# A change to a kernel

A Trainium2 kernel in Tile for eight cores. Each change is traced through the code before it is run; then its result is given, and at the end why.

## The inputs

From the reference program:

~~~python
D_MODEL = 1024
BATCH = 1
SEQ = 512
DEPTH = 2
CHUNK = 64
N_MIXERS = 2
EPS = 1e-6
SSD_EXPAND = 2
SSD_D_INNER = SSD_EXPAND * D_MODEL
SSD_HEAD_DIM = 64
SSD_N_HEADS = SSD_D_INNER // SSD_HEAD_DIM
SSD_N_GROUPS = 8
SSD_HEADS_PER_GROUP = SSD_N_HEADS // SSD_N_GROUPS
SSD_D_STATE = 128
SSD_CONV_W = 4
SSD_BC_DIM = SSD_N_GROUPS * SSD_D_STATE
SSD_CONV_DIM = SSD_D_INNER + 2 * SSD_BC_DIM
SSD_IN_DIM = SSD_D_INNER + SSD_CONV_DIM + SSD_N_HEADS
SC_WIDTH = D_MODEL
SC_CONV_W = 3
FFN_HIDDEN = 2816
FFN_CONV_W = 3
N_SSD_LAYERS = (DEPTH + 1) // 2
N_SC_LAYERS = DEPTH // 2
kernel_name = "hybrid_ssd_shortconv_convffn_sandwich"
_drawn_inputs = setup_float32
def setup_float32(seed: int = 0) -> dict:
    key = jax.random.key(0)
    ks = jax.random.split(key, 20)
    f32 = jnp.float32
    nrm = lambda k, shape, s: jax.random.normal(k, shape, f32) * s
    x = jax.random.normal(ks[0], (BATCH, SEQ, D_MODEL), f32)
    gains = lambda k: 1.0 + nrm(k, (DEPTH, D_MODEL), 0.02)
    dt0 = jnp.exp(jax.random.uniform(ks[8], (N_SSD_LAYERS, SSD_N_HEADS), f32,
                                     np.float32(np.log(1e-3)), np.float32(np.log(1e-1))))
    return {
        "x": x,
        "mix_pre_g": gains(ks[1]),
        "mix_post_g": gains(ks[2]),
        "ffn_pre_g": gains(ks[3]),
        "ffn_post_g": gains(ks[4]),
        "ssd_w_in": nrm(ks[5], (N_SSD_LAYERS, D_MODEL, SSD_IN_DIM), D_MODEL ** -0.5),
        "ssd_conv_w": nrm(ks[6], (N_SSD_LAYERS, SSD_CONV_W, SSD_CONV_DIM), SSD_CONV_W ** -0.5),
        "ssd_conv_b": nrm(ks[7], (N_SSD_LAYERS, SSD_CONV_DIM), 0.01),
        "ssd_dt_bias": dt0 + jnp.log(-jnp.expm1(-dt0)),
        "ssd_A_log": jnp.log(jax.random.uniform(ks[9], (N_SSD_LAYERS, SSD_N_HEADS), f32, 1.0, 16.0)),
        "ssd_D": 1.0 + nrm(ks[10], (N_SSD_LAYERS, SSD_N_HEADS), 0.1),
        "ssd_norm_w": 1.0 + nrm(ks[11], (N_SSD_LAYERS, SSD_D_INNER), 0.02),
        "ssd_w_out": nrm(ks[12], (N_SSD_LAYERS, SSD_D_INNER, D_MODEL), SSD_D_INNER ** -0.5),
        "sc_w_in": nrm(ks[13], (N_SC_LAYERS, D_MODEL, 3 * SC_WIDTH), D_MODEL ** -0.5),
        "sc_conv_w": nrm(ks[14], (N_SC_LAYERS, SC_CONV_W, SC_WIDTH), SC_CONV_W ** -0.5),
        "sc_w_out": nrm(ks[15], (N_SC_LAYERS, SC_WIDTH, D_MODEL), SC_WIDTH ** -0.5),
        "ffn_w_up": nrm(ks[16], (DEPTH, D_MODEL, 2 * FFN_HIDDEN), D_MODEL ** -0.5),
        "ffn_conv_w": nrm(ks[17], (DEPTH, FFN_CONV_W, FFN_HIDDEN), FFN_CONV_W ** -0.5),
        "ffn_conv_b": nrm(ks[18], (DEPTH, FFN_HIDDEN), 0.01),
        "ffn_w_down": nrm(ks[19], (DEPTH, FFN_HIDDEN, D_MODEL), FFN_HIDDEN ** -0.5),
    }
def setup_float32(seed=0):
    import zlib
    import numpy as np
    out = dict(_drawn_inputs(seed))
    spreads = {}
    factors = {'ffn_post_g': 3.155, 'ssd_conv_b': 3.454, 'ffn_conv_b': 6.286}
    for name, (base, spread) in spreads.items():
        noise = np.random.default_rng([zlib.crc32(name.encode()), seed]).standard_normal(out[name].shape)
        drawn = base * np.exp(spread * noise) if base else spread * noise
        out[name] = __import__('jax').numpy.asarray(drawn.astype(out[name].dtype))
    for name, factor in factors.items():
        out[name] = (out[name] * factor).astype(out[name].dtype)
    return out
def setup_inputs():
    return {k: jnp.asarray(v).astype(jnp.bfloat16) for k, v in setup_float32(0).items()}
~~~

## The kernel

This version passes the check below.

~~~python
import concourse.bass as bass
from concourse import mybir
from concourse.masks import make_identity
A = mybir.AluOpType
F = mybir.ActivationFunctionType
BF = mybir.dt.bfloat16
F32 = mybir.dt.float32
ALL = ("core_a", "core_b", "hbm")
RG = [list(range(8))]
EPS = 1e-6
NJ = 4
T = 128
D = 1024
def input_shard_spec():
    return {
        "ssd_w_out": (None, ALL, None),
        "ffn_w_down": (None, ALL, None),
        "sc_w_out": (None, ALL, None),
        "ssd_norm_w": (None, ALL),
        "sc_conv_w": (None, None, ALL),
        "ffn_conv_w": (None, None, ALL),
        "ffn_conv_b": (None, ALL),
        "ssd_dt_bias": (None, ALL),
        "ssd_A_log": (None, ALL),
        "ssd_D": (None, ALL),
    }
def kernel(tc, ins, outs):
    from contextlib import ExitStack
    with ExitStack() as ctx:
        _Kernel(tc, ins, outs, ctx).build()
class _Kernel:
    def __init__(self, tc, ins, outs, ctx):
        self.tc, self.nc, self.ins, self.out = tc, tc.nc, ins, outs[0]
        self.ctx = ctx
        pool = lambda name, bufs, **k: ctx.enter_context(tc.tile_pool(name=name, bufs=bufs, **k))
        self.const = pool("const", 1)
        self.work = pool("work", 2)
        self.small = pool("small", 2)
        self.ps = pool("ps", 2, space=bass.MemoryType.PSUM)
        self.ps1 = pool("ps1", 1, space=bass.MemoryType.PSUM)
    def c(self, name, shape, dt=BF):
        return self.const.tile(shape, dt, name=name)
    def w(self, tag, shape, dt=BF):
        return self.work.tile(shape, dt, name=tag, tag=tag)
    def s(self, tag, shape, dt=F32):
        return self.small.tile(shape, dt, name=tag, tag=tag)
    def p(self, tag, shape, dt=F32):
        return (self.ps if tag in ("u2", "dn") else self.ps1).tile(shape, dt, name="ps_" + tag, tag=tag)
    def constants(self):
        nc = self.nc
        self.ident = self.c("ident", [128, 128])
        make_identity(nc, self.ident[:])
        self.ident4 = self.c("ident4", [4, 4], F32)
        nc.vector.tensor_copy(self.ident4[:], self.ident[0:4, 0:4])
        self.tri = self.c("tri", [128, 128])
        nc.gpsimd.memset(self.tri[:], 1.0)
        nc.gpsimd.affine_select(out=self.tri[:], in_=self.tri[:], compare_op=A.is_ge, fill=0.0, base=0,
                                pattern=[[1, 128]], channel_multiplier=-1)
        self.ones = self.c("ones", [128, 128])
        nc.gpsimd.memset(self.ones[:], 1.0)
        self.epst = self.c("epst", [128, 1], F32)
        nc.vector.memset(self.epst[:], EPS)
        self.sel = self.c("sel", [128, 16])
        with nc.allow_low_precision("0/1 selection matrix, exact"):
            nc.vector.tensor_reduce(out=self.sel[:], in_=self.ident[:].rearrange("p (s t) -> p t s", s=8),
                                    axis=mybir.AxisListType.X, op=A.add)
        self.eps2 = self.c("eps2", [128, 1], F32)
        nc.vector.memset(self.eps2[:], EPS * EPS)
        self.sele = self.c("sele", [128, 16])
        nc.vector.tensor_scalar(self.sele[:], self.sel[:], EPS * D / 2048, None, A.mult)
        self.selc = self.c("selc", [32, 16])
        nc.vector.tensor_tensor(self.selc[:], self.ident[0:32, 0:16], self.ident[0:32, 16:32], A.add)
    def loads(self):
        nc, ins = self.nc, self.ins
        pid = nc.sync.partition_id()
        def ld(out, in_):
            return nc.sync.dma_start(out=out, in_=in_)
        later = self.later = []
        cw, cb = ins["ssd_conv_w"], ins["ssd_conv_b"]
        x = ins["x"]
        self.xo = self.c("xo", [64, D])
        xs = x[0].rearrange("(j t) d -> j t d", j=NJ)[:, bass.ds(pid * 16, 16), :]
        ld(self.xo[:], xs)
        self.pr0 = self.c("pr0", [2, D])
        ld(self.pr0[:], ins["mix_pre_g"][:, :])
        wi = ins["ssd_w_in"][0].rearrange("(k p) c -> p k c", p=128)
        self.wx = self.c("wx", [128, 8, 256])
        self.wb = self.c("wb", [128, 8, 128])
        self.wc = self.c("wc", [128, 8, 128])
        self.wz = self.c("wz", [128, 8, 256])
        self.wdt = self.c("wdt", [128, 8, 32])
        ld(self.wdt[:], wi[:, :, 6144:6176])
        ld(self.wx[:], wi[:, :, bass.ds(pid * 256 + 2048, 256)])
        self.hp = self.c("hp", [128, 3, 4])
        self.prow = self.c("prow", [32, D])
        prow = self.prow
        nc.vector.memset(prow[:], 0.0)
        self.brow = self.c("brow", [128, 512])
        nc.vector.memset(self.brow[:], 0.0)
        ld(self.hp[:, 0, :], ins["ssd_dt_bias"][0:1, :].to_broadcast([128, 4]))
        ld(self.hp[:, 1, :], ins["ssd_A_log"][0:1, :].to_broadcast([128, 4]))
        ld(self.wb[:], wi[:, :, bass.ds(pid * 128 + 4096, 128)])
        ld(self.brow[0:1, 0:256], cb[:, bass.ds(pid * 256, 256)])
        ld(self.brow[0:1, 256:384], cb[:, bass.ds(pid * 128 + 2048, 128)])
        ld(self.brow[0:1, 384:512], cb[:, bass.ds(pid * 128 + 3072, 128)])
        ld(self.wc[:, 0:4, :], wi[:, 0:4, bass.ds(pid * 128 + 5120, 128)])
        ld(self.hp[:, 2, :], ins["ssd_D"][0:1, :].to_broadcast([128, 4]))
        pa = nc.gpsimd.partition_id()
        la = lambda out, in_: nc.gpsimd.dma_start(out=out, in_=in_)
        la(prow[8:12, 0:256], cw[0, :, bass.ds(pa * 256, 256)])
        la(prow[8:12, 256:384], cw[0, :, bass.ds(pa * 128 + 2048, 128)])
        la(prow[8:12, 384:512], cw[0, :, bass.ds(pa * 128 + 3072, 128)])
        def add(out, in_):
            later.append(lambda: ld(out, in_))
        add(self.wc[:, 4:8, :], wi[:, 4:8, bass.ds(pid * 128 + 5120, 128)])
        for k in (0, 4):
            add(self.wz[:, k:k + 4, :], wi[:, k:k + 4, bass.ds(pid * 256, 256)])
        add(prow[13:14, 0:256], ins["ssd_norm_w"][0:1, :])
        for i, n in enumerate(("mix_pre_g", "mix_post_g", "ffn_pre_g", "ffn_post_g")):
            add(prow[2 * i:2 * i + 2, :], ins[n][:, :])
        add(prow[14:17, 0:128], ins["sc_conv_w"][0, :, :])
        add(prow[17:23, 0:352], ins["ffn_conv_w"][:, :, :].rearrange("l t i -> (l t) i"))
        add(prow[23:25, 0:352], ins["ffn_conv_b"][:, :])
        self.wo = self.c("wo", [128, 2, D])
        for b in range(2):
            add(self.wo[:, b, :], ins["ssd_w_out"][0, b * 128:b * 128 + 128, :])
        self.wg, self.wv, self.wd = [], [], []
        self.wsc = self.c("wsc", [128, 8, 3, 128])
        self.wso = self.c("wso", [128, D])
        for l in range(2):
            up = ins["ffn_w_up"][l].rearrange("(k p) c -> p k c", p=128)
            dn = ins["ffn_w_down"][l]
            g = self.c(f"wg{l}", [128, 8, 384])
            v = self.c(f"wv{l}", [128, 8, 384])
            d = self.c(f"wd{l}", [128, 3, D])
            nc.gpsimd.memset(g[:, :, 352:384], 0.0)
            nc.gpsimd.memset(v[:, :, 352:384], 0.0)
            for t, o in ((g, 0), (v, 2816)):
                for k in range(0, 8, 2):
                    add(t[:, k:k + 2, 0:352], up[:, k:k + 2, bass.ds(pid * 352 + o, 352)])
            for b, n in enumerate((128, 128, 96)):
                add(d[0:n, b, :], dn[b * 128:b * 128 + n, :])
            self.wg.append(g)
            self.wv.append(v)
            self.wd.append(d)
            if l == 0:
                ws = ins["sc_w_in"][0].rearrange("(k p) c -> p k c", p=128)
                for i in range(3):
                    for k in (0, 4):
                        add(self.wsc[:, k:k + 4, i, :], ws[:, k:k + 4, bass.ds(pid * 128 + i * 1024, 128)])
                add(self.wso[:], ins["sc_w_out"][0])
    def fetch(self, n, after=True):
        for _ in range(n):
            if self.later:
                i = self.later.pop(0)()
                if after:
                    self.tc.add_manual_dep(
                        i.ins, self.mark.ins.name,
                        mybir.DependencyInfo(mybir.DependencyClass.Sync, mybir.DependencyReason.DATA),
                        reason="pace the weight loads")
    def own_tokens(self):
        with self.tc.high_priority(offset=5000):
            px = self.first_norm()
        self.res = []
        for j in range(NJ):
            q = self.c(f"res{j}", [128, 8, 16], F32)
            self.nc.vector.tensor_copy(q[:], px[:, :, 16 * j:16 * j + 16])
            self.res.append(q)
    def first_norm(self):
        nc = self.nc
        px = self.p("u1", [128, 8, 64], BF)
        for k in range(8):
            nc.tensor.transpose(px[:, k, :], self.xo[:, k * 128:(k + 1) * 128], self.ident[0:64, 0:64])
        pg = self.p("u2", [128, 8, 2], BF)
        for k in range(8):
            nc.tensor.transpose(pg[:, k, :], self.pr0[:, k * 128:(k + 1) * 128], self.ident[0:2, 0:2])
        sq = self.w("sgs", [128, 8, 64])
        nc.scalar.activation(sq[:], px[:], F.Square)
        ss = self.p("ch", [128, 64])[:]
        for k in range(8):
            nc.tensor.matmul(ss, self.ones[:], sq[:, k, :], start=k == 0, stop=k == 7)
        self.warm(4)
        g0 = self.c("g0", [128, 8], F32)
        nc.vector.tensor_copy(g0[:], pg[:, :, 0])
        xg = self.w("sgl", [128, 8, 64], F32)
        nc.vector.tensor_tensor(xg[:], px[:], g0[:].unsqueeze(2).to_broadcast([128, 8, 64]), A.mult)
        r = self.rstd(ss, D, [128, 64], "r0")
        obs = []
        for j in range(NJ):
            ob = self.s(f"ob0{j}", [128, 8, 16], BF)
            t = slice(16 * j, 16 * j + 16)
            i = nc.vector.tensor_tensor(ob[:], xg[:, :, t], r[:, t].unsqueeze(1).to_broadcast([128, 8, 16]), A.mult)
            obs.append(ob)
            if j < 2:
                self.gather(0, j, ob)
            if j == 1:
                self.mark = self.mark0 = i
                self.fetch(1)
        pdt = self.p("sm", [16, 4, 32])
        for j in range(NJ):
            for k in range(8):
                self.mark = nc.tensor.matmul(pdt[:, j, :], obs[j][:, k, :], self.wdt[:, k, :], start=k == 0, stop=k == 7)
        dsnd = self.c("dsnd", [16, 4, 32], F32)
        nc.scalar.copy(dsnd[:], pdt[:])
        cc, sem = self.cc, self.cc.sems[40]
        inc = cc.remote_dma_broadcast_einops(self.dtr[:], dsnd[:], remote_sem=sem,
                                             rearrange="R t j (S h) -> S (R t) j h", sizes={"S": 8, "R": 8})
        cc.wait_inc(sem, inc, acquire=[self.dtr[:]])
        for j in range(2, NJ):
            self.gather(0, j, obs[j])
        return px
    def warm(self, n, tag="cv"):
        scr = self.p(tag, [128, 512])
        for _ in range(n):
            self.nc.tensor.matmul(scr[:].rearrange("p (h l) -> p h l", h=4), self.ident[:],
                                  self.tri[:].unsqueeze(1).to_broadcast([128, 4, 128]), start=True, stop=True)
    def conv_params(self):
        nc = self.nc
        pt = self.p("u2", [128, 4, 32], BF)
        for k in range(4):
            nc.tensor.transpose(pt[:, k, :], self.prow[:, k * 128:(k + 1) * 128], self.ident[0:32, 0:32])
        self.cwt = self.c("cwt", [128, 4, 4], F32)
        nc.vector.tensor_copy(self.cwt[:], pt[:, :, 8:12])
        self.dg = self.c("dg", [128, 16, 128])
        for b in range(4):
            for t in range(4):
                if b == 3:
                    nc.scalar.activation(self.dg[:, 4 * b + t, :], self.ident[:], F.Copy, scale=self.cwt[:, b, t:t + 1])
                else:
                    nc.vector.tensor_scalar(self.dg[:, 4 * b + t, :], self.ident[:], self.cwt[:, b, t:t + 1], None, A.mult)
    def params(self):
        nc = self.nc
        pt = self.p("u2", [128, 8, 32], BF)
        for k in range(8):
            nc.tensor.transpose(pt[:, k, :], self.prow[:, k * 128:(k + 1) * 128], self.ident[0:32, 0:32])
        self.prm = self.c("prm", [128, 8, 32], F32)
        nc.vector.tensor_copy(self.prm[:], pt[:])
        prm = self.prm
        self.g_post = [prm[:, :, 2], prm[:, :, 6], prm[:, :, 3], prm[:, :, 7]]
        self.g_next = [prm[:, :, 4], prm[:, :, 1], prm[:, :, 5], None]
        for b in range(2):
            nc.vector.tensor_scalar(self.wo[:, b, :], self.wo[:, b, :], prm[:, b, 13:14], None, A.mult)
    def rstd(self, ss, n, shape, tag, eps=None):
        nc = self.nc
        l = self.s(tag + "l", shape)
        nc.scalar.activation(l[:], ss, F.Ln, bias=(eps or self.epst)[:], scale=1.0 / n)
        r = self.s(tag + "r", shape)
        nc.scalar.activation(r[:], l[:], F.Exp, scale=-0.5)
        return r
    def gather(self, s, j, ob):
        cc, hr = self.cc, self.hr[s, j]
        sem = cc.sems[16 + s * NJ + j]
        inc = cc.remote_dma_broadcast_einops(hr[:], ob[:].rearrange("p k t -> p (k t)"), remote_sem=sem,
                                             repeat="R p f -> S p R f")
        cc.wait_inc(sem, inc, acquire=[hr[:]])
        hv = hr[:].rearrange("p r (k t) -> p r k t", k=8)
        self.h[s, j] = lambda k: hv[:, :, k, :]
    def dt_all(self):
        nc = self.nc
        nega = self.c("nega", [128, 4], F32)
        self.tc.add_manual_dep(
            nc.scalar.activation(nega[:], self.hp[:, 1, :], F.Exp).ins, self.mark0.ins.name,
            mybir.DependencyInfo(mybir.DependencyClass.Sync, mybir.DependencyReason.DATA), reason="after the first sends")
        nc.vector.tensor_scalar(nega[:], nega[:], -1.0, None, A.mult)
        b44 = lambda v: v.unsqueeze(1).to_broadcast([128, 4, 4])
        sh = [128, 4, 4]
        v = self.c("dtv", sh, F32)
        nc.vector.tensor_tensor(v[:], self.dtr[:], b44(self.hp[:, 0, :]), A.add)
        e = self.c("dte", sh, F32)
        nc.scalar.activation(e[:], v[:], F.Abs)
        nc.scalar.activation(e[:], e[:], F.Exp, scale=-1.0)
        nc.scalar.activation(e[:], e[:], F.Ln, bias=1.0)
        self.dt = self.c("dt", sh, F32)
        nc.vector.scalar_tensor_tensor(self.dt[:], v[:], 0.0, e[:], A.max, A.add)
        a = self.c("dta", sh, F32)
        nc.vector.tensor_tensor(a[:], self.dt[:], b44(nega[:]), A.mult)
        ab = self.ab = self.c("dtab", [128, 2, 16])
        af = a[:].rearrange("p j h -> p (j h)")
        nc.vector.tensor_copy(ab[:, 0, :], af)
        nc.vector.tensor_tensor(ab[:, 1, :], af, ab[:, 0, :], A.subtract)
        pd = self.p("sm", [128, 3, 16])
        for i in range(2):
            nc.tensor.matmul(pd[:, 1, :], self.tri[:], ab[:, i, :], start=i == 0, stop=i == 1)
        for i in range(2):
            nc.tensor.matmul(pd[:, 2, :], self.ones[:], ab[:, i, :], start=i == 0, stop=i == 1)
        nacs = self.nacs = self.c("nacs", [128, 16], F32)
        nc.vector.tensor_scalar(nacs[:], pd[:, 1, :], -1.0, None, A.mult)
        acs = self.c("acsb", [128, 2, 16])
        nc.vector.tensor_copy(acs[:, 0, :], pd[:, 1, :])
        nc.vector.tensor_tensor(acs[:, 1, :], pd[:, 1, :], acs[:, 0, :], A.subtract)
        pt = self.p("u2", [32, 128], BF)
        nc.tensor.transpose(pt[:], acs[:].rearrange("p i c -> p (i c)"), self.ident[:])
        self.acst = self.c("acst", [32, 128])
        nc.vector.tensor_copy(self.acst[:], pt[:])
        self.dec = self.c("dec", [128, 16], F32)
        nc.vector.tensor_tensor(self.dec[:], pd[:, 2, :], nacs[:], A.add)
        nc.scalar.activation(self.dec[:], self.dec[:], F.Exp)
        self.etot = self.c("etot", [128, 16], F32)
        nc.scalar.activation(self.etot[:], pd[:, 2, :], F.Exp)
    def skip(self):
        nc = self.nc
        self.dch = self.c("dch", [128, 2], F32)
        hd = self.hp[:, 2, :].rearrange("p (b e) -> p e b", e=2)
        for e in range(2):
            nc.vector.tensor_copy(self.dch[64 * e:64 * e + 64, :], hd[64 * e:64 * e + 64, e, :])
        self.dgd = self.c("dgd", [128, 2, 128])
        for b in range(2):
            nc.vector.tensor_scalar(self.dgd[:, b, :], self.ident[:], self.dch[:, b:b + 1], None, A.mult)
    def decay(self, j):
        nc = self.nc
        rb = self.p("dn", [128, 4, 128])
        for hd in range(4):
            c = 4 * j + hd
            nc.tensor.matmul(rb[:, hd, :], self.selc[:, c:c + 1].to_broadcast([32, 128]), self.acst[:], start=hd == 0,
                             stop=True, skip_group_check=True)
        et = None
        if j > 0:
            et = self.c(f"et{j}", [128, 4, 128])
            nc.scalar.activation(et[:], rb[:], F.Exp)
        lf = self.w("sgl", [128, 4, 128], F32)
        nc.vector.tensor_tensor(lf[:], rb[:], self.nacs[:, 4 * j:4 * j + 4].unsqueeze(2).to_broadcast([128, 4, 128]), A.add)
        nc.vector.tensor_scalar(lf[:], lf[:], 0.0, None, A.min)
        lt = self.c(f"lt{j}", [128, 4, 128])
        nc.scalar.activation(lt[:], lf[:], F.Exp)
        self.ssd[j] = (et, lt)
    def sigmoid(self, src, shape, tag):
        nc = self.nc
        n = shape[1]
        e = self.w("sge", [128, 4, 128])[:, 0:n, :]
        nc.scalar.activation(e, src, F.Exp, scale=-1.0)
        nc.vector.tensor_scalar(e, e, 1e18, None, A.min)
        l = self.w("sgl", [128, 4, 128], F32)[:, 0:n, :]
        nc.scalar.activation(l, e, F.Ln, bias=1.0)
        sg = self.w("sgs", [128, 4, 128])[:, 0:n, :]
        nc.scalar.activation(sg, l, F.Exp, scale=-1.0)
        return sg
    def conv(self, out, buf, src, taps, w, bias):
        nc = self.nc
        for b in range(src.shape[1]):
            nc.scalar.activation(out[:, b, :], src[:, b, :], F.Identity, scale=w(b, taps - 1),
                                 bias=0.0 if bias is None else bias(b))
        for b in range(src.shape[1]):
            for t in range(taps - 1):
                nc.vector.scalar_tensor_tensor(out[:, b, :], buf[:, b, t:t + T], w(b, t), out[:, b, :], A.mult, A.add)
    def padded(self, key, j, blocks, pad):
        nc = self.nc
        t = self.w(f"pad{key}", [128, blocks, pad + T])
        if j == 0:
            nc.gpsimd.memset(t[:, :, 0:pad], 0.0)
        else:
            nc.gpsimd.tensor_copy(t[:, :, 0:pad], self.prev[key][:, :, T:T + pad])
        self.prev[key] = t
        return t
    def in_proj(self, dst, wt, h):
        for k in range(8):
            self.mark = self.nc.tensor.matmul(dst, wt(k), h(k), start=k == 0, stop=k == 7)
    def ssd_x(self, j):
        nc = self.nc
        h = self.h[0, j]
        pa = self.p("ch" if j == 1 else "u1", [128, 4, 128])
        for b, wt in enumerate((self.wx[:, :, 0:128], self.wx[:, :, 128:256], self.wb[:], self.wc[:])):
            self.in_proj(pa[:, b, :], lambda k: wt[:, k, :], h)
        xb = self.padded("ssd", j, 4, 3)
        nc.scalar.copy(xb[:, :, 3:], pa[:])
        self.mid.setdefault((0, j), {})["xb"] = xb
    def ssd_z(self, j):
        nc = self.nc
        pz = self.p("u2", [128, 2, 128])
        for b in range(2):
            self.in_proj(pz[:, b, :], lambda k: self.wz[:, k, b * 128:b * 128 + 128], self.h[0, j])
            if b == 0:
                yield
        zs = self.sigmoid(pz[:], [128, 2, 128], "sz")
        zg = self.w("zg", [128, 2, 128])
        nc.vector.tensor_tensor(zg[:], pz[:], zs, A.mult)
        self.mid.setdefault((0, j), {})["zg"] = zg
        yield
    def ssd_conv(self, j):
        nc, xb = self.nc, self.mid[0, j]["xb"]
        cv = self.p("cv", [128, 4, 128])
        for b in range(4):
            for t in range(4):
                nc.tensor.matmul(cv[:, b, :], self.dg[:, 4 * b + t, :], xb[:, b, t:t + T], start=t == 0, stop=False)
            nc.tensor.matmul(cv[:, b, :], self.brow[:, b * 128:b * 128 + 128], self.ones[:], start=False, stop=True)
        sg = self.sigmoid(cv[:], [128, 4, 128], "sx")
        xs = self.w("xs", [128, 4, 128])
        nc.vector.tensor_tensor(xs[:], cv[:], sg, A.mult)
        self.mid[0, j]["xs"] = xs
    def ssd_b(self, j):
        nc, m = self.nc, self.mid[0, j]
        et, lt = self.ssd[j]
        xs = m["xs"]
        sm = m["sm"] = self.p("sm", [128, 400])
        cb = sm[:, 0:128]
        nc.tensor.matmul(cb, xs[:, 2, :], xs[:, 3, :], start=True, stop=True)
        tr = self.p("u2", [128, 3, 128], BF)
        for b in range(3):
            nc.tensor.transpose(tr[:, b, :], xs[:, b, :], self.ident[:])
        xdt = m["xdt"] = self.w("xdt", [128, 4, 64])
        nc.vector.tensor_tensor(xdt[:], tr[:, 0:2, :].rearrange("p b (e q) -> p (b e) q", e=2),
                                self.dt[:, j, :].unsqueeze(2).to_broadcast([128, 4, 64]), A.mult)
        cm = self.w("cbm", [128, 128])
        nc.vector.tensor_tensor(cm[:], cb, self.tri[:], A.mult)
        pl = m["pl"] = self.w("pl", [128, 4, 128])
        nc.vector.tensor_tensor(pl[:], lt[:], cm[:].unsqueeze(1).to_broadcast([128, 4, 128]), A.mult)
        if j > 0:
            ct = m["ct"] = self.w("ct", [128, 4, 128])
            nc.vector.tensor_tensor(ct[:], et[:], xs[:, 3:4, :].to_broadcast([128, 4, 128]), A.mult)
        if 0 < j < NJ - 1:
            sd = m["sd"] = self.w("stated", [128, 4, 64], F32)
            nc.gpsimd.tensor_tensor(sd[:], self.state[:],
                                    self.etot[:, 4 * j:4 * j + 4].unsqueeze(2).to_broadcast([128, 4, 64]), A.mult)
        if j < NJ - 1:
            bt = m["bt"] = self.w("bt", [128, 128])
            nc.scalar.copy(bt[:], tr[:, 2, :])
            xdd = m["xdd"] = self.w("xdd", [128, 4, 64])
            nc.gpsimd.tensor_tensor(xdd[:], xdt[:], self.dec[:, 4 * j:4 * j + 4].unsqueeze(2).to_broadcast([128, 4, 64]),
                                    A.mult)
    def ssd_y(self, j):
        nc, m = self.nc, self.mid[0, j]
        xs, xdt, pl = m["xs"], m["xdt"], m["pl"]
        y = self.p("u2", [128, 2, 128])
        for b in range(2):
            nc.tensor.matmul(y[:, b, :], self.dgd[:, b, :], xs[:, b, :], start=b == 0, stop=False, skip_group_check=True)
        for hd in range(4):
            o = y[64 * (hd % 2):64 * (hd % 2) + 64, hd // 2, :]
            nc.tensor.matmul(o, xdt[:, hd, :], pl[:, hd, :], start=False, stop=j == 0, skip_group_check=True)
            if j > 0:
                nc.tensor.matmul(o, self.stateb[:, hd, :], m["ct"][:, hd, :], start=False, stop=True,
                                 skip_group_check=True)
        if j < NJ - 1:
            sn = m["sm"][:, 128:384].rearrange("p (h q) -> p h q", h=4)
            nc.tensor.matmul(m["sm"][:, 128:384], m["bt"][:], m["xdd"][:].rearrange("p h q -> p (h q)"), start=True,
                             stop=True)
            st = self.w("state", [128, 4, 64], F32)
            if j == 0:
                nc.vector.tensor_copy(st[:], sn)
            else:
                sd = m["sd"]
                nc.vector.tensor_tensor(st[:], sd[:], sn, A.add)
            sb = self.w("stateb", [128, 4, 64])
            nc.gpsimd.tensor_copy(sb[:], st[:])
            self.state, self.stateb = st, sb
        u = m["u"] = self.w("u", [128, 2, 128])
        nc.vector.tensor_tensor(u[:], y[:], m["zg"][:], A.mult)
        uq = m["uq"] = self.w("uq", [128, 2, 128])
        nc.vector.tensor_tensor(uq[:], u[:], u[:], A.mult)
    def ssd_o(self, j):
        nc, m = self.nc, self.mid[0, j]
        return self.down(0, j, [(m["u"][:, b, :], self.wo[:, b, :]) for b in range(2)], (m["sm"][:, 384:385], m["uq"]))
    def ffn_g(self, s, j):
        nc, l = self.nc, s // 2
        pg = self.p("u1", [128, 3, 128])
        for b in range(3):
            self.in_proj(pg[:, b, :], lambda k: self.wg[l][:, k, b * 128:b * 128 + 128], self.h[s, j])
        gb = self.padded(f"ffn{l}", j, 3, 2)
        nc.scalar.copy(gb[:, :, 2:], pg[:])
        cv = self.w("fcv", [128, 3, 128])
        self.conv(cv, gb, pg, 3, lambda b, t: self.prm[:, b, 17 + 3 * l + t:18 + 3 * l + t],
                  lambda b: self.prm[:, b, 23 + l:24 + l])
        self.mid[s, j] = {"cv": cv, "sg": self.sigmoid(cv[:], [128, 3, 128], "fs")}
    def ffn_v(self, s, j):
        nc, l, m = self.nc, s // 2, self.mid[s, j]
        pv = self.p("u2", [128, 3, 128])
        for b in range(3):
            self.in_proj(pv[:, b, :], lambda k: self.wv[l][:, k, b * 128:b * 128 + 128], self.h[s, j])
            if b == 1:
                yield
        gv = self.w("fgv", [128, 3, 128])
        nc.vector.tensor_tensor(gv[:], m["cv"][:], pv[:], A.mult)
        hid = m["hid"] = self.w("fhid", [128, 3, 128])
        nc.vector.tensor_tensor(hid[:], gv[:], m["sg"], A.mult)
        yield
    def ffn_d(self, s, j):
        hid, wd = self.mid[s, j]["hid"], self.wd[s // 2]
        return self.down(s, j, [(hid[0:n, b, :], wd[0:n, b, :]) for b, n in enumerate((128, 128, 96))])
    def sc_i(self, j):
        nc = self.nc
        pc = self.p("u1", [128, 128])
        self.in_proj(pc[:], lambda k: self.wsc[:, k, 1, :], self.h[2, j])
        gg = self.w("scg", [128, 128])
        nc.scalar.copy(gg[:], pc[:])
        ub = self.padded("sc", j, 1, 2)
        yield
        pv = self.p("cv", [128, 128])
        self.in_proj(pv[:], lambda k: self.wsc[:, k, 2, :], self.h[2, j])
        nc.vector.tensor_tensor(ub[:, 0, 2:], gg[:], pv[:], A.mult)
        cv = self.w("sccv", [128, 1, 128])
        self.conv(cv, ub, ub[:, :, 2:], 3, lambda b, t: self.prm[:, b, 14 + t:15 + t], None)
        self.mid[2, j] = cv
        yield
    def sc_g(self, j):
        nc = self.nc
        pb = self.p("u2", [128, 128])
        self.in_proj(pb[:], lambda k: self.wsc[:, k, 0, :], self.h[2, j])
        hid = self.w("schid", [128, 128])
        nc.vector.tensor_tensor(hid[:], self.mid[2, j][:, 0, :], pb[:], A.mult)
        self.mid[2, j] = hid
        yield
    def sc_d(self, j):
        return self.down(2, j, [(self.mid[2, j][:], self.wso[:])])
    def down(self, s, j, pairs, ssq=None):
        nc, cc = self.nc, self.cc
        extra = 8 if s == 0 else 0
        snd = self.w("snd", [128, D + 8])[:, 0:D + extra]
        for n in range(2):
            dn = self.p("dn", [128, 512])
            for b, (l, r) in enumerate(pairs):
                nc.tensor.matmul(dn[:], l, r[:, n * 512:n * 512 + 512], start=b == 0, stop=b == len(pairs) - 1)
            if (s, j) == (3, NJ - 1):
                half = snd[:, n * 512:n * 512 + 512]
                nc.vector.tensor_copy(half[:, 0:224], dn[:, 0:224])
                nc.scalar.copy(half[:, 224:512], dn[:, 224:512])
                dst = self.rv[s, j][:, n * 512:n * 512 + 512]
                sem = cc.sems[(s * NJ + j, 41)[n]]
                inc = cc.remote_dma_broadcast_einops(dst, half, remote_sem=sem, rearrange="R (S t) d -> S (R t) d",
                                                     sizes={"S": 8, "R": 8})
                cc.wait_inc(sem, inc, acquire=[dst])
                yield
            elif n == 0:
                nc.scalar.copy(snd[:, 0:512], dn[:])
                yield
                if ssq is not None:
                    sp, uq = ssq
                    for b in range(2):
                        nc.tensor.matmul(sp, uq[:, b, :], self.ones[:, 0:1], start=b == 0, stop=b == 1)
                    nc.vector.tensor_copy(snd[:, D:D + extra], sp.to_broadcast([128, extra]))
            else:
                nc.vector.tensor_copy(snd[:, 512:1024], dn[:])
        if (s, j) == (3, NJ - 1):
            return
        rv = self.rv[s, j]
        sem = cc.sems[s * NJ + j]
        inc = cc.remote_dma_broadcast_einops(rv[:], snd, remote_sem=sem, rearrange="R (S t) d -> S (R t) d",
                                             sizes={"S": 8, "R": 8})
        cc.wait_inc(sem, inc, acquire=[rv[:]])
        yield
    def chain(self, s, j):
        nc, cc = self.nc, self.cc
        rv = self.rv[s, j]
        ch = self.p("ch", [128, 10, 16])
        mt = ch[:, 0:8, :]
        for k in range(8):
            nc.tensor.matmul(mt[:, k, :], rv[:, k * 128:k * 128 + 128], self.sel[:], start=True, stop=True)
        sq = self.s("csq", [128, 8, 16], BF)
        nc.scalar.activation(sq[:], mt, F.Square)
        mg = self.s("cmg", [128, 8, 16])
        bc = lambda g: g.unsqueeze(2).to_broadcast([128, 8, 16])
        rbc = lambda r: r[:].unsqueeze(1).to_broadcast([128, 8, 16])
        nc.vector.tensor_tensor(mg[:], mt, bc(self.g_post[s]), A.mult)
        yield
        st = (ch if s == 0 else self.p("sm", [128, 10, 16]))[:, 8:10, :]
        for k in range(8):
            nc.tensor.matmul(st[:, 0, :], self.ones[:], sq[:, k, :], start=k == 0, stop=k == 7 and s > 0)
        if s == 0:
            nc.tensor.matmul(st[:, 0, :], rv[:, D:D + 1].to_broadcast([128, 128]), self.sele[:], start=False, stop=True)
        r1 = self.rstd(st[:, 0, :], D, [128, 16], "c1", self.eps2 if s == 0 else self.epst)
        nc.vector.tensor_tensor(mg[:], mg[:], rbc(r1), A.mult)
        res = self.res[j]
        if s < 3:
            nc.vector.tensor_tensor(res[:], res[:], mg[:], A.add)
            sq2 = self.s("csq2", [128, 8, 16], BF)
            nc.scalar.activation(sq2[:], res[:], F.Square)
            yield
            if s > 0:
                st = self.p("sm", [128, 10, 16])[:, 8:10, :]
            xg = self.s("cxg", [128, 8, 16])
            nc.vector.tensor_tensor(xg[:], res[:], bc(self.g_next[s]), A.mult)
            for k in range(8):
                nc.tensor.matmul(st[:, 1, :], self.ones[:], sq2[:, k, :], start=k == 0, stop=k == 7)
            r2 = self.rstd(st[:, 1, :], D, [128, 16], "c2")
            ob = self.s("cob", [128, 8, 16], BF)
            nc.vector.tensor_tensor(ob[:], xg[:], rbc(r2), A.mult)
            self.gather(s + 1, j, ob)
        else:
            ob = self.s("cob", [128, 8, 16], BF)
            nc.vector.tensor_tensor(ob[:], res[:], mg[:], A.add)
            yield
            ot = self.w("snd", [128, D + 8])
            pos = [self.p(t, [16, 4, 128], BF) for t in ("cv", "sm")]
            for k in range(8):
                nc.tensor.transpose(pos[k // 4][:, k % 4, :], ob[:, k, :], self.ident[:])
            for i in range(2):
                src = ot[0:16, 512 * i:512 * i + 512]
                pin = pos[i][:].rearrange("p k t -> p (k t)")
                nc.vector.tensor_copy(src[:, 0:288], pin[:, 0:288])
                nc.scalar.copy(src[:, 288:512], pin[:, 288:512])
                q = 16 * (2 * j + i)
                dst = self.last[q:q + 16]
                sem = cc.sems[32 + 2 * j + i]
                inc = cc.remote_dma_broadcast_einops(dst, src, remote_sem=sem, repeat="R p f -> S p R f")
                cc.wait_inc(sem, inc, acquire=[dst])
                o = self.out[0, j * T:(j + 1) * T, 512 * i:512 * i + 512]
                nc.sync.dma_start(out=o.rearrange("(r p) d -> p r d", p=16), in_=dst)
        yield
    def build(self):
        nc, tc = self.nc, self.tc
        self.h, self.ssd, self.mid, self.prev = {}, {}, {}, {}
        nc.scalar.preload_act_table_set("natural_log_exp_and_others")
        self.constants()
        self.loads()
        self.rv, self.hr = {}, {}
        self.last = self.c("last", [128, 8, 512])
        for s in range(4):
            for j in range(NJ):
                self.rv[s, j] = self.c(f"rv{s}{j}", [128, D + (8 if s == 0 else 0)])
                self.hr[s, j] = self.c(f"hr{s}{j}", [128, 8, 128])
        self.dtr = self.c("dtr", [128, 4, 4], F32)
        shared = [t[:] for t in (self.dtr, *self.rv.values(), *self.hr.values(), self.last)]
        with tc.collective(replica_groups=RG, shared_outs=shared, sems=42) as cc:
            self.cc = cc
            with tc.manual_schedule(engines={mybir.EngineType.PE, mybir.EngineType.Pool}):
                self.order()
    def order(self):
        N = 4 * NJ
        tc = self.tc
        chains, gens = {}, {}
        def C(n):
            if n not in chains:
                chains[n] = self.chain(*divmod(n, NJ))
            with tc.high_priority(offset=400):
                next(chains[n])
        def G(key, make):
            if key not in gens:
                gens[key] = make()
            next(gens[key])
        def F1(n):
            s, j = divmod(n, NJ)
            G(("f1", n), lambda: self.ssd_z(j) if s == 0 else self.sc_g(j) if s == 2 else self.ffn_v(s, j))
        def F0(n):
            s, j = divmod(n, NJ)
            if s == 0:
                self.ssd_x(j)
            elif s == 2:
                G(("f0", n), lambda: self.sc_i(j))
            else:
                self.ffn_g(s, j)
        def O(n):
            s, j = divmod(n, NJ)
            G(("o", n), lambda: self.ssd_o(j) if s == 0 else self.sc_d(j) if s == 2 else self.ffn_d(s, j))
        DC = self.decay
        def hot(f, j):
            with tc.high_priority(offset=300):
                f(j)
        B = lambda j: hot(self.ssd_b, j)
        Y = lambda j: hot(self.ssd_y, j)
        V = self.ssd_conv
        self.own_tokens()
        self.fetch(2)
        self.warm(1)
        self.conv_params()
        F0(0)
        F0(1)
        self.fetch(4)
        V(0)
        self.dt_all()
        DC(0)
        F1(0)
        F1(0)
        self.skip()
        self.fetch(4)
        DC(1)
        F0(2)
        self.fetch(2)
        B(0)
        DC(2)
        V(1)
        self.params()
        Y(0)
        self.fetch(2)
        F1(1)
        F1(1)
        O(0)
        O(0)
        self.fetch(2)
        B(1)
        F0(3)
        DC(3)
        self.fetch(2)
        V(2)
        Y(1)
        C(0)
        F1(2)
        F1(2)
        self.fetch(2)
        O(1)
        C(0)
        O(1)
        B(2)
        C(0)
        V(3)
        self.fetch(2)
        Y(2)
        F1(3)
        C(1)
        F1(3)
        self.fetch(2)
        F0(4)
        O(2)
        C(1)
        O(2)
        self.fetch(3)
        B(3)
        C(1)
        F1(4)
        Y(3)
        C(2)
        F1(4)
        self.fetch(2)
        O(3)
        C(2)
        O(3)
        def ffn(n):
            F0(n)
            self.fetch(2)
            C(n - 3)
            F1(n)
            C(n - 2)
            F1(n)
            C(n - 2)
            self.fetch(1)
            O(n - 1)
            O(n - 1)
        for n in (5, 6):
            ffn(n)
        F0(7)
        C(4)
        self.fetch(3)
        O(6)
        O(6)
        F1(7)
        C(5)
        F1(7)
        C(5)
        for n in (8, 9, 10, 11):
            F0(n)
            self.fetch(1)
            C(n - 3)
            if n > 8:
                C(n - 2)
            O(n - 1)
            O(n - 1)
            C(n - 2)
            F0(n)
            self.fetch(1)
            if n == 8:
                C(n - 2)
            F1(n)
        for n in (12, 13, 14):
            ffn(n)
        with tc.high_priority(offset=450):
            F0(15)
        C(12)
        with tc.high_priority(offset=450):
            F1(15)
        C(13)
        with tc.high_priority(offset=450):
            F1(15)
        C(13)
        O(14)
        O(14)
        with tc.high_priority(offset=450):
            O(15)
            O(15)
        C(13)
        C(14)
        C(14)
        self.warm(3, "u1")
        C(14)
        C(15)
        C(15)
        self.warm(3, "u1")
        C(15)
~~~

## The check

Each version is built for the chip and then run in the instruction-level simulator with its race detector on. The run must end, and the outputs must be finite and agree with the reference within bounds. A version can fail by a data race, a semaphore race, a deadlock, NaN or inf, wrong values, a read of memory that it has not written, or a refusal by the build. The simulator fills memory that was never written with NaN and refuses most reads of bytes that still belong to an earlier tile. Tile gives a tile its slot at its first write; tiles of one tag take their slots in the order in which the code first writes them, while other ready work may be reordered; a deadlock over slots is found when the kernel is built. The race detector takes semaphore waits and drains, with what follows from them, as order. Queue order serves between TensorE's matmuls and transposes, except in the row-tile case below; on another engine it does not order a compute instruction's write after an earlier compute instruction's read, whatever the distance. It also counts as data races, when nothing orders them, two engines on one PSUM bank and 32-partition quadrant, reads included; two matmuls from different row tiles of one tiling mode into one bank and quadrant; and two Pool instructions in which different Q7 cores both read or both write the same 16 partitions, the cores being counted from each operand's start partition. A wait on an engine's compute instruction covers its earlier compute instructions. Most reads of SBUF or PSUM bytes last written under another tensor's name are refused, padding included.

## Change 1, to the kernel above

~~~diff
--- before.py
+++ after.py
@@ -78,11 +78,11 @@
         later = self.later = []
         cw, cb = ins["ssd_conv_w"], ins["ssd_conv_b"]
         x = ins["x"]
-        self.xo = self.c("xo", [64, D])
+        self.xo = self.w("snd", [128, D + 8])[0:64, 0:D]
         xs = x[0].rearrange("(j t) d -> j t d", j=NJ)[:, bass.ds(pid * 16, 16), :]
-        ld(self.xo[:], xs)
-        self.pr0 = self.c("pr0", [2, D])
-        ld(self.pr0[:], ins["mix_pre_g"][:, :])
+        ld(self.xo, xs)
+        self.pr0 = self.w("snd", [128, D + 8])[0:2, 0:D]
+        ld(self.pr0, ins["mix_pre_g"][:, :])
         wi = ins["ssd_w_in"][0].rearrange("(k p) c -> p k c", p=128)
         self.wx = self.c("wx", [128, 8, 256])
         self.wb = self.c("wb", [128, 8, 128])
@@ -97,6 +97,8 @@
         nc.vector.memset(prow[:], 0.0)
         self.brow = self.c("brow", [128, 512])
         nc.vector.memset(self.brow[:], 0.0)
+        self.frow = self.c("frow", [128, 2, 384])
+        nc.gpsimd.memset(self.frow[:], 0.0)
         ld(self.hp[:, 0, :], ins["ssd_dt_bias"][0:1, :].to_broadcast([128, 4]))
         ld(self.hp[:, 1, :], ins["ssd_A_log"][0:1, :].to_broadcast([128, 4]))
         ld(self.wb[:], wi[:, :, bass.ds(pid * 128 + 4096, 128)])
@@ -121,6 +123,8 @@
         add(prow[14:17, 0:128], ins["sc_conv_w"][0, :, :])
         add(prow[17:23, 0:352], ins["ffn_conv_w"][:, :, :].rearrange("l t i -> (l t) i"))
         add(prow[23:25, 0:352], ins["ffn_conv_b"][:, :])
+        for l in range(2):
+            add(self.frow[0:1, l, 0:352], ins["ffn_conv_b"][l:l + 1, :])
         self.wo = self.c("wo", [128, 2, D])
         for b in range(2):
             add(self.wo[:, b, :], ins["ssd_w_out"][0, b * 128:b * 128 + 128, :])
@@ -233,6 +237,7 @@
         pt = self.p("u2", [128, 8, 32], BF)
         for k in range(8):
             nc.tensor.transpose(pt[:, k, :], self.prow[:, k * 128:(k + 1) * 128], self.ident[0:32, 0:32])
+        self.dgf = self.c("dgf", [128, 9, 128])
         self.prm = self.c("prm", [128, 8, 32], F32)
         nc.vector.tensor_copy(self.prm[:], pt[:])
         prm = self.prm
@@ -448,6 +453,10 @@
     def ssd_o(self, j):
         nc, m = self.nc, self.mid[0, j]
         return self.down(0, j, [(m["u"][:, b, :], self.wo[:, b, :]) for b in range(2)], (m["sm"][:, 384:385], m["uq"]))
+    def ffn_diag(self, l, i):
+        b, t = divmod(i, 3)
+        self.nc.gpsimd.tensor_scalar(self.dgf[:, i, :], self.ident[:], self.prm[:, b, 17 + 3 * l + t:18 + 3 * l + t], None,
+                                     A.mult)
     def ffn_g(self, s, j):
         nc, l = self.nc, s // 2
         pg = self.p("u1", [128, 3, 128])
@@ -455,10 +464,24 @@
             self.in_proj(pg[:, b, :], lambda k: self.wg[l][:, k, b * 128:b * 128 + 128], self.h[s, j])
         gb = self.padded(f"ffn{l}", j, 3, 2)
         nc.scalar.copy(gb[:, :, 2:], pg[:])
+        if (s, j) in ((1, 0), (3, NJ - 1)):
+            yield
+            cv = self.p("cv", [128, 3, 128])
+            for b in range(3):
+                nc.tensor.matmul(cv[:, b, :], self.frow[:, l, b * 128:b * 128 + 128], self.ones[:], start=True, stop=False)
+                for t in range(3):
+                    nc.tensor.matmul(cv[:, b, :], self.dgf[:, 3 * b + t, :], gb[:, b, t:t + T], start=False, stop=t == 2)
+            sg = self.sigmoid(cv[:], [128, 3, 128], "fs")
+            gv = self.w("fcv", [128, 3, 128])
+            nc.vector.tensor_tensor(gv[:], cv[:], sg, A.mult)
+            self.mid[s, j] = {"cv": gv, "sg": None}
+            yield
+            return
         cv = self.w("fcv", [128, 3, 128])
         self.conv(cv, gb, pg, 3, lambda b, t: self.prm[:, b, 17 + 3 * l + t:18 + 3 * l + t],
                   lambda b: self.prm[:, b, 23 + l:24 + l])
         self.mid[s, j] = {"cv": cv, "sg": self.sigmoid(cv[:], [128, 3, 128], "fs")}
+        yield
     def ffn_v(self, s, j):
         nc, l, m = self.nc, s // 2, self.mid[s, j]
         pv = self.p("u2", [128, 3, 128])
@@ -466,9 +489,13 @@
             self.in_proj(pv[:, b, :], lambda k: self.wv[l][:, k, b * 128:b * 128 + 128], self.h[s, j])
             if b == 1:
                 yield
+        hid = m["hid"] = self.w("fhid", [128, 3, 128])
+        if m["sg"] is None:
+            nc.vector.tensor_tensor(hid[:], m["cv"][:], pv[:], A.mult)
+            yield
+            return
         gv = self.w("fgv", [128, 3, 128])
         nc.vector.tensor_tensor(gv[:], m["cv"][:], pv[:], A.mult)
-        hid = m["hid"] = self.w("fhid", [128, 3, 128])
         nc.vector.tensor_tensor(hid[:], gv[:], m["sg"], A.mult)
         yield
     def ffn_d(self, s, j):
@@ -634,7 +661,7 @@
             elif s == 2:
                 G(("f0", n), lambda: self.sc_i(j))
             else:
-                self.ffn_g(s, j)
+                G(("f0", n), lambda: self.ffn_g(s, j))
         def O(n):
             s, j = divmod(n, NJ)
             G(("o", n), lambda: self.ssd_o(j) if s == 0 else self.sc_d(j) if s == 2 else self.ffn_d(s, j))
@@ -666,6 +693,8 @@
         DC(2)
         V(1)
         self.params()
+        for i in range(9):
+            self.ffn_diag(0, i)
         Y(0)
         self.fetch(2)
         F1(1)
@@ -698,14 +727,15 @@
         F0(4)
         O(2)
         C(1)
+        F0(4)
         O(2)
         self.fetch(3)
+        F1(4)
+        F1(4)
         B(3)
         C(1)
-        F1(4)
         Y(3)
         C(2)
-        F1(4)
         self.fetch(2)
         O(3)
         C(2)
@@ -713,6 +743,9 @@
         def ffn(n):
             F0(n)
             self.fetch(2)
+            if n < 8:
+                for i in range(3):
+                    self.ffn_diag(1, 3 * (n - 5) + i)
             C(n - 3)
             F1(n)
             C(n - 2)
@@ -724,6 +757,8 @@
         for n in (5, 6):
             ffn(n)
         F0(7)
+        for i in range(6, 9):
+            self.ffn_diag(1, i)
         C(4)
         self.fetch(3)
         O(6)
@@ -752,6 +787,7 @@
             F0(15)
         C(12)
         with tc.high_priority(offset=450):
+            F0(15)
             F1(15)
         C(13)
         with tc.high_priority(offset=450):
~~~

### Trace

1. The diff, hunk by hunk.
 - `loads`, first hunk: `xo` and `pr0` leave the const pool and become slices of two "snd" tiles [128, 1032] bf16 in the work pool (2 slots).
 - `loads`, second hunk: `frow` [128, 2, 384] bf16 is added and zeroed on Pool.
 - `loads`, third hunk: two `add(self.frow[0:1, l, 0:352], ...)` entries go into `self.later`, before the `wo` entries.
 - `params`: allocates `dgf` [128, 9, 128] bf16.
 - `ffn_diag`: new Pool `tensor_scalar` writing `dgf[:, i, :]`.
 - `ffn_g`: becomes a generator. For (1,0) and (3,3) it convolves on TensorE into PSUM tag "cv"; otherwise it keeps the old path and yields at the end.
 - `ffn_v`: `hid` is allocated earlier, with a branch for `sg is None`.
 - `order`: `F0` goes through `G`; nine `ffn_diag(0, i)` follow `params()`; a second `F0(4)` is added; both `F1(4)` calls move before `B(3)`; `ffn_diag(1, ...)` is spread over n = 5, 6, 7; a second `F0(15)` is added.

2. "snd" slots. Does the rotation of two slots hold? `xo` is first written by the first load (slot 0) and `pr0` by the second (slot 1). The third "snd" tile is `down(0, 0)`, whose first write is `nc.scalar.copy(snd[:, 0:512], dn[:])` in O(0). The readers of `xo` and `pr0` are the transposes in `first_norm`, long before, and they depend on nothing in `down`, so both slots are released. The transposes read only `[0:64, 0:D]` and `[0:2, 0:D]`, which the loads wrote. Later `down` tiles write all of the columns they send. Closed.

3. Space. Two 2048-byte const rows go, 4096 bytes per partition in all. `frow` takes 2·384·2 = 1536 and `dgf` takes 9·128·2 = 2304, together 3840. Growth is negative before padding, so this closes.

4. Do the two new entries in `later` shift what each `fetch` delivers? `fetch(n)` pops n entries from the front, so positions matter. The list after the change:
 - 1: `wc[:, 4:8]`
 - 2–3: `wz`
 - 4: `prow[13:14]` (`ssd_norm_w`)
 - 5–8: the four gains
 - 9: `sc_conv_w`
 - 10: `ffn_conv_w`
 - 11: `ffn_conv_b`
 - 12–13: `frow` (new)
 - 14–15: `wo[:, 0, :]` and `wo[:, 1, :]`
 - 16–19: `wg0`, 20–23: `wv0`, 24–26: `wd0`
 - 27–32: `wsc`, 33: `wso`
 - 34–37: `wg1`, 38–41: `wv1`, 42–44: `wd1`

 Before the change, `wo` was 12–13.

5. The pops ahead of `self.params()`. `first_norm` calls `self.fetch(1)` at j == 1: total 1. In `order`: `self.fetch(2)` after `own_tokens` makes 3; `self.fetch(4)` after `F0(1)` makes 7; `self.fetch(4)` after `self.skip()` makes 11; `self.fetch(2)` after `F0(2)` makes 13. `B(0)`, `DC(2)`, `V(1)` and `params()` then follow with no other fetch. The diff alters no fetch count. Before the change entry 13 was the second `wo` half, so the old count fitted exactly. Now 13 pops end at `frow[0:1, 1, 0:352]`.

6. What does `params()` read? `prm` comes from `prow`, whose rows are complete at entry 11; that part holds. Next comes `nc.vector.tensor_scalar(self.wo[:, b, :], self.wo[:, b, :], prm[:, b, 13:14], None, A.mult)` for b = 0, 1. Its in0 is `wo`. Is there any other writer of `wo` before this? The only writers are the two `later` entries and this in-place scaling; no memset touches it. Entries 14 and 15 are popped by the `self.fetch(2)` after `Y(0)`, later in the code. Dependencies follow the traced order, so the DMA would be ordered after the scaling as a write after it. The VectorE instruction therefore reads 2 × 1024 columns of `wo` with nothing written. `wo` is a const tile of its own, with no earlier data under that name. This read happens on every schedule.

7. What would follow. The scaling would produce NaN from the fill. The DMA would then overwrite `wo` with unscaled `ssd_w_out`, so O(0) would use weights without `ssd_norm_w` (1 plus 0.02 noise). The first event remains the read in step 6.

8. Other fetch deadlines. After `params` the totals are 15 (after `Y(0)`), 17, 19, 21, 23, and 25 before `F0(4)`; `wg0` (19) is in time. The following `fetch(3)` makes 28, so `F1(4)` has `wv0` (23), and O(4) inside `ffn(5)` has `wd0` (26). Then come 30 and, over ffn(5) and ffn(6), 36; the 3 after `F0(7)` make 39. `wsc` (32) is in time for `F0(8)`, and `wso` (33) for the first `sc_d`. Stage 2 pops the remaining five (44) before n = 12. Only `wo` misses.

9. The PSUM convolution. For each b the bias matmul has `start=True`, then three taps have `start=False`. Groups run one after another in one 2 KiB bank (3·128·4 = 1536 bytes). The Trainium skill's PSUM page says `first_mm` clears bits over the whole bank, not data; each earlier group is finished when the next clears, so its sums stay. `frow` rows 1–127 and columns 352–383 are zeroed, so the K = 128 contraction adds the bias only. Closed.

10. `ffn_diag` operands: `dgf`, `ident` and `prm` are all SBUF, so Pool is legal. All nine `dgf` blocks for l = 0 precede the second `F0(4)`. The l = 1 blocks are rewritten at n = 5, 6, 7, after those matmuls were traced, and Tile orders the write after the read. They are complete before n = 15. Closed.

11. Generators. `F0(4)` and `F0(15)` are each called twice, so `mid` is set before `F1`. Every other FFN `F0` runs once to its final `yield`, after setting `mid`. `ffn_v` in the new branch multiplies `gv = cv·sigmoid(cv)` by `pv`, the same product as before. Moving `F1(4)` ahead of `B(3)` leaves its inputs `h[1, 0]` and `mid[1, 0]` ready: the third `C(0)` gathers, and the second `F0(4)` precedes. Closed.

12. Forecast. The one fault found is certain: two extra queue entries ahead of `wo` make `params()` scale `wo` before either load of it is issued. The first effect is a read of never-written memory; NaN is its consequence, and a report by that symptom is the nearest alternative. The new convolution itself shows no fault.

Verdict before the run: it reads memory that it has not written, or goes out of bounds (chance of passing: 3 in 100).

### Result

The version read memory that it had not written, or went out of bounds.

~~~text
concourse.bass_interp.WorkerFailure: Worker process crashed during simulation: 1 (exit code 1), 2 (exit code 1), 3 (exit code 1), 4 (exit code 1), 5 (exit code 1), 6 (exit code 1), 7 (exit code 1), 8 (exit code 1)
Worker 1 raised RuntimeError: Attempt to read data for sbuf tensor wo_165 (id: 26) accessed memory that's uninitialized
(The other workers' errors are in this exception's `raised`, and on stderr.)
~~~

## Trying a fix

Step 6 found this fault: tensor `wo_165` is `self.wo`, whose two loads are entries 14 and 15 while `params()` runs after 13 pops. A repair must restore entries 12 and 13 to `wo`; queuing the `frow` loads behind them changes no fetch count.

~~~diff
--- before.py
+++ after.py
@@ -124,9 +124,9 @@
         add(prow[17:23, 0:352], ins["ffn_conv_w"][:, :, :].rearrange("l t i -> (l t) i"))
         add(prow[23:25, 0:352], ins["ffn_conv_b"][:, :])
-        for l in range(2):
-            add(self.frow[0:1, l, 0:352], ins["ffn_conv_b"][l:l + 1, :])
         self.wo = self.c("wo", [128, 2, D])
         for b in range(2):
             add(self.wo[:, b, :], ins["ssd_w_out"][0, b * 128:b * 128 + 128, :])
+        for l in range(2):
+            add(self.frow[0:1, l, 0:352], ins["ffn_conv_b"][l:l + 1, :])
         self.wg, self.wv, self.wd = [], [], []
         self.wsc = self.c("wsc", [128, 8, 3, 128])
~~~

Both `wo` halves are issued by pop 13, before the scaling. The `frow` rows become entries 14 and 15, popped after `Y(0)` and well before the second `F0(4)`. Entries from 16 on keep their places, so `wg0`, `wv0` and `wd0` remain in time. No space or instruction is added. What remains is the TensorE convolution and the moved `F1(4)`, never reached by the failed run; no slot cycle or wrong operand is visible there. Chance of passing: 90 in 100.

The patched version passed the check.

The run confirms the reordered queue in the simulator; the patched version was not run on a chip. The patch cures the fault and gives up no part of the change or overlap that the code shows. "A repair must restore entries 12 and 13 to `wo`" is too strong: two more pops before `self.params()`, 15 in all, would also load `wo` in time. The moved `F1(4)` and the convolution passed only together with the rest.

## Why change 1 failed

A load held in `self.later` exists for Tile only once `fetch` pops it, and Tile orders accesses as traced, so an access traced before that pop cannot wait for the load. The rule comes from the code. Before the change the pop count just covered `wo`. By the code the result on a chip would be wrong too: it would scale stale bytes, then load `ssd_w_out` over them, leaving the output weights without `ssd_norm_w`. Not run.

The trace in hindsight. Steps 4 to 6 decided it and hold. The patched version bears out steps 2, 9, 10 and 11 for the simulator only, since it keeps those lines.

To carry over. When entries are inserted into a queue that counted `fetch` calls drain, recount the pops before each access to what the inserted entries and those behind them load; here the old count fitted `wo` exactly.
